# A change to a kernel

A Trainium2 kernel in raw Bass. Each change is traced through the code before it is run; then its result is given, and at the end why.

## The inputs

From the reference program:

~~~python
D_MODEL = 2048
BATCH = 1
SEQ = 256
DEPTH = 1
ATTN_HEAD_DIM = 64
D_ATTN = D_MODEL // 2
N_ATTN_HEADS = D_ATTN // ATTN_HEAD_DIM
ROT_DIM = ATTN_HEAD_DIM // 4
ROPE_THETA = 500000.0
DILATED_PATTERNS = ((128, 1), (512, 4), (2048, 16))
ATTN_BLOCK = 128
SSM_HEAD_DIM = 64
D_SSM = D_MODEL // 2
N_SSM_HEADS = D_SSM // SSM_HEAD_DIM
SSM_GROUPS = 4
SSM_STATE = 128
CONV_WIDTH = 4
SSD_CHUNK = 128
D_CONV = D_SSM + 2 * SSM_GROUPS * SSM_STATE
DT_MIN = 1e-3
DT_MAX = 1e-1
D_MIX = D_ATTN + D_SSM
D_IN = 3 * D_ATTN + D_SSM + D_CONV + N_SSM_HEADS
N_MEM = 256
N_CROSS_HEADS = 4
CROSS_HEAD_DIM = 128
D_CROSS = N_CROSS_HEADS * CROSS_HEAD_DIM
D_FF = 4 * D_MODEL
EPS = 1e-6
PLE_DIM = 256
RMS_EPS = 1e-6
N_HEADS = 16
QK_NOPE_DIM = 128
QK_ROPE_DIM = 64
V_HEAD_DIM = 128
QK_HEAD_DIM = QK_NOPE_DIM + QK_ROPE_DIM
Q_LORA_RANK = 768
KV_LORA_RANK = 512
ROPE_THETA_2 = 10000.0
Q_BLOCK = 128
D_RNN = D_MODEL
RNN_BLOCKS = 16
RNN_BLOCK_DIM = D_RNN // RNN_BLOCKS
LRU_C = 8.0
def setup_inputs(seed=0):
    out = dict(first_inputs(seed))
    for name, value in second_inputs(seed + 1).items():
        if name != "x":
            out[name + "_2"] = value
    return out
def setup_inputs(seed=0):
    import zlib
    import numpy as np
    out = dict(_drawn_inputs(seed))
    spreads = {}
    factors = {'g_q': 4.307,
     'g_k': 3.848,
     'g_attn_out': 3.756,
     'conv_b': 3.072,
     'g_ssm_out': 4.007,
     'g_cross': 8.0,
     'g_mem': 8.0,
     'g_cq': 8.0,
     'g_ck': 8.0,
     'g_mlp': 2.855,
     'b_gate_2': 62.296,
     'q_norm_2': 8.0,
     'kv_norm_2': 5.996,
     'conv_b_2': 41.584,
     'b_rg_a_2': 200.0,
     'b_rg_x_2': 64.0,
     'ple_norm_2': 200.0,
     'w_rg_a_2': 64.0,
     'w_rg_x_2': 7.306,
     'lru_lambda_2': 60.336,
     'ffn_norm_2': 8.0,
     'w_peer_q_2': 4.476,
     'peer_subkeys_2': 4.473,
     'peer_u_2': 4.93,
     'peer_v_2': 4.438,
     'p_2': 6.385,
     'w_ple_gate_2': 8.0,
     'w_ple_proj_2': 6.396}
    for name, (base, spread) in spreads.items():
        noise = np.random.default_rng([zlib.crc32(name.encode()), seed]).standard_normal(out[name].shape)
        drawn = base * np.exp(spread * noise) if base else spread * noise
        out[name] = jnp.asarray(drawn.astype(out[name].dtype))
    for name, factor in factors.items():
        out[name] = (out[name] * factor).astype(out[name].dtype)
    return out
~~~

## The kernel

This version passes the check below. Parts that the changes do not touch are left out, as marked.

~~~python
from contextlib import ExitStack
import numpy as np
import concourse.bass as bass
from concourse import mybir
F32 = mybir.dt.float32
U32 = mybir.dt.uint32
I32 = mybir.dt.int32
R32 = mybir.dt.float32r
ALU = mybir.AluOpType
ACT = mybir.ActivationFunctionType
AXX = mybir.AxisListType.X
NEG = -1e30
# ... lines 13 to 15 left out
NRAW = 5
NPAIR = 4
# ... lines 18 to 35 left out
class Queue:
    def __init__(self, sem, chain):
        self.sem, self.chain, self.n, self.ops, self.seen = sem, chain, 0, [], {}
    def wait(self, toks):
        for t in toks:
            if t is None:
                continue
            if isinstance(t, list):
                self.wait(t)
                continue
            sem, v, key = t
            if self.seen.get(key, 0) < v:
                self.seen[key] = v
                self.ops.append((0, sem, v))
    def __call__(self, fn, *toks, inc=True):
        self.wait(toks)
        if self.chain and self.n:
            self.wait([self.tok()])
        self.ops.append((1, fn, inc))
        if inc:
            self.n += 1
        return self.tok()
    def tok(self):
        return (self.sem, self.n, id(self))
    def play(self, eng):
        for kind, a, b in self.ops:
            if kind == 0:
                eng.wait_ge(a, b)
            elif kind == 1:
                ins = a(eng)
                if b:
                    ins.then_inc(self.sem, 1)
# ... lines 68 to 70 left out
class Slot:
    def __init__(self, ap, sem):
        self.ap, self.sem, self.n, self.free = ap, sem, 0, None
        SLOTS.append(self)
    def fill(self, q, fn, *toks):
        q.wait([self.free, *toks])
        self.n += 16
        q.ops.append((2, fn, self.sem))
        return (self.sem, self.n, id(self))
class Bank:
    def __init__(self, ap):
        self.ap, self.free = ap, None
class Ring:
    def __init__(self, items):
        self.items, self.at = items, 0
    def next(self):
        self.at += 1
        return self.items[(self.at - 1) % len(self.items)]
def step(g):
    if g is not None:
        try:
            next(g)
        except StopIteration:
            pass
def drain(g):
    for _ in g:
        pass
def pipeline(gens):
    live = []
    gens = list(gens)
    while gens or live:
        if gens:
            live.append(gens.pop(0))
        for g in list(live):
            try:
                next(g)
# ... lines 107 to 109 left out
def twice(g):
    for _ in g:
        step(g)
        yield
def build(nc, A, out):
    ctx = ExitStack()
    with ctx:
        def sb(name, shape, dt=F32):
            return ctx.enter_context(nc.sbuf_tensor(name, shape, dt))
        def sem(name):
            return ctx.enter_context(nc.semaphore(name))
# ... lines 121 to 126 left out
        with nc.sbuf_tensor("BIG", [128, 20480], F32) as BIG:
            pass
        BIGR = sb("BIGR", [128, 20480], R32)
        RAW = sb("RAW", [128, NRAW, UNIT])
        HL = sb("HL", [128, NPAIR, 2, UNIT], R32)
# ... lines 132 to 134 left out
        TMP = sb("TMP", [128, 2, 1024])
# ... lines 136 to 140 left out
        PS = [ctx.enter_context(nc.psum_tensor(f"ps{i}", [128, 512], F32)) for i in range(8)]
# ... lines 142 to 147 left out
        PE = Queue(sem("s_pe"), False)
        V = Queue(sem("s_v"), True)
        S = Queue(sem("s_a"), True)
        G = Queue(sem("s_g"), True)
        SP = Queue(sem("s_sp"), False)
        raws = Ring([Slot(RAW[:, i, :], sem(f"s_w{i}")) for i in range(NRAW)])
        pairs = Ring([Bank(HL[:, i, :, :]) for i in range(NPAIR)])
        dense_banks = Ring([Bank(PS[i][:, :]) for i in range(3)])
        norm_bank = Bank(PS[3][:, :])
        score_banks = Ring([Bank(PS[4][:, :]), Bank(PS[5][:, :])])
        tr_bank = Bank(PS[6][:, :])
        out_bank = Bank(PS[7][:, :])
        tmp_free = [None, None]
# ... lines 161 to 167 left out
        def mm(o, l, r, start, stop, *toks, inc=False):
            return PE(lambda e: e.matmul(o, l, r, start=start, stop=stop, skip_group_check=True), *toks, inc=inc)
        def tr(o, i, *toks, inc=False):
            k = i.shape[0]
            return PE(lambda e: e.transpose(o, i, con("ident")[0:k, 0:k]), *toks, inc=inc)
        def act(o, i, f, *toks, bias=0.0, scale=1.0, acc=None):
            if acc is not None:
                return S(lambda e: e.activation(o, i, f, bias=bias, scale=scale, accum_out=acc), *toks)
            return S(lambda e: e.activation(o, i, f, bias=bias, scale=scale), *toks)
        def scopy(o, i, *toks):
            return S(lambda e: e.copy(o, i), *toks)
        def ts(o, i, s1, s2, op0, op1, *toks):
            if s2 is None:
                return V(lambda e: e.tensor_scalar(o, i, s1, None, op0), *toks)
            return V(lambda e: e.tensor_scalar(o, i, s1, s2, op0, op1), *toks)
        def tt(o, a, b, op, *toks):
            return V(lambda e: e.tensor_tensor(o, a, b, op), *toks)
# ... lines 185 to 190 left out
        def load(dst, src, name, q=None):
            s = Slot(dst, sem(name))
            return s.fill(q or S, lambda e: e.dma_start(dst, src))
        t_con = load(CON[:, :], A["consts"], "s_con")
        t_vec = load(VEC[:, :], A["vecs"], "s_vec")
        XQ = [Slot(X[:, 4 * i:4 * i + 4, :], sem(f"s_x{i}")) for i in range(4)]
        t_x = [q.fill(S, lambda e, i=i, q=q: e.dma_start(q.ap, A["xT"][:, 4 * i:4 * i + 4, :])) for i, q in enumerate(XQ)]
# ... lines 198 to 204 stand in the diff
            a = scopy(hi, src, toks, war)
            return tt(lo, src, hi.bitcast(F32), ALU.subtract, a)
        class Act:
            def __init__(self, hi, lo):
                self.hi, self.lo, self.tok = hi, lo, [None] * hi.shape[1]
            def cut(self, src, c0, n, toks, war=None):
                t = split(src, self.hi[:, c0:c0 + n, :], self.lo[:, c0:c0 + n, :], toks, war)
                for c in range(c0, c0 + n):
                    self.tok[c] = t
                return t
        def hs_act():
# ... lines 216 to 242 stand in the diff
            return p, t
        def products(o, p, w0, a, k, first, last, *toks, end=False):
            wh, wl = p.ap[:, 0, w0:w0 + 128], p.ap[:, 1, w0:w0 + 128]
            mm(o, wh, a.hi[:, k, :], first, False, a.tok[k], *toks)
            mm(o, wh, a.lo[:, k, :], False, False)
            return mm(o, wl, a.hi[:, k, :], False, last, inc=end)
        def dense(n, K, cw, a, evac, bg=None, parts=1):
            c = 0
            for _ in range(n):
# ... lines 252 to 254 left out
                for u in range(parts):
                    p, t = take(K * cw)
                    for j in range(cw // 128):
                        if u == 0:
                            b = dense_banks.next()
                        x, k0 = (a[u], 0) if isinstance(a, list) else (a, u * K)
                        for k in range(K):
                            last = products(b.ap[:, 0:T], p, k * cw + j * 128, x, k0 + k, u == 0 and k == 0,
                                            u == parts - 1 and k == K - 1, t, b.free, end=(k == K - 1))
# ... lines 264 to 267 left out
                    step(bg)
            return last
        def dense_tok(n, K, cw, a, evac, bg=None, parts=1):
            for c in range(n):
                bs = [dense_banks.next() for _ in range(2)]
                for u in range(parts):
                    p, t = take(K * cw)
                    for i, b in enumerate(bs):
                        o = b.ap[:, 0:cw]
                        for k in range(K):
                            wh, wl = p.ap[:, 0, k * cw:k * cw + cw], p.ap[:, 1, k * cw:k * cw + cw]
                            xh, xl = [x[:, u * K + k, i * 128:i * 128 + 128] for x in (a.hi, a.lo)]
                            end = u == parts - 1 and k == K - 1
                            mm(o, xh, wh, u == 0 and k == 0, False, t, b.free, a.tok[u * K + k])
                            mm(o, xh, wl, False, False)
                            last = mm(o, xl, wh, False, end, inc=(k == K - 1))
# ... lines 284 to 286 left out
                    step(bg)
            return last
        class Squares:
            def __init__(self, nch):
                self.nch, self.n, self.todo = nch, 0, []
            def add(self, src, m, *toks):
                i = tmp_at[0] % 2
                tmp_at[0] += 1
                sq = TMP[:, i, 0:m * T].rearrange("p (c t) -> p c t", t=T)
                a = act(sq, src, ACT.Square, *toks, tmp_free[i])
                self.todo.append((i, sq, m, a))
            def flush(self):
                for i, sq, m, a in self.todo:
                    for k in range(m):
                        self.last = mm(norm_bank.ap[:, 0:T], con("ones"), sq[:, k, :], self.n == 0,
                                       self.n == self.nch - 1, a, norm_bank.free, inc=(k == m - 1))
                        self.n += 1
                    tmp_free[i] = self.last
# ... lines 305 to 313 left out
        def sums(src, nch, toks):
            sq = Squares(nch)
            for c0 in range(0, nch, 4):
                m = min(4, nch - c0)
                sq.add(src[:, c0:c0 + m, :], m, toks if len(toks) < nch else toks[c0:c0 + m])
                yield
                sq.flush()
            return sq
        def rms_steps(src, nch, dst, gain, n, toks, war=None, sq=None, keep=None, d0=0, scale=None):
            R = scale
            if R is None:
                if sq is None:
                    sq = yield from sums(src, nch, toks)
                sq.flush()
# ... lines 328 to 330 left out
                rstd(sq.last, R, n, rs_free[r])
            c0 = 0
            while c0 < nch:
                m = min(1 if c0 == 0 else 3 if c0 == 1 else 4, nch - c0)
                if keep is None:
# ... lines 336 to 338 left out
                for c in range(m):
                    t = stt(buf[:, c, :], src[:, c0 + c, :], gain(c0 + c), R, ALU.mult, ALU.mult, toks,
                            war if i is None else tmp_free[i])
                if scale is None:
                    rs_free[r] = t
                t = dst.cut(buf[:, 0:m, :], d0 + c0, m, t, war)
                if i is not None:
                    tmp_free[i] = t
# ... lines 347 to 351 left out
        def head_rstd(src, nch, per, n, toks, dst):
            rows = nch * per
            name, w = ("sel2", 30) if per == 2 else ("sel1", 3)
            sel = con(name)
            bk = score_banks.next()
            for c0 in range(0, nch, 4):
                i = tmp_at[0] % 2
                tmp_at[0] += 1
                sq = TMP[:, i, :].rearrange("p (c t) -> p c t", t=T)
                a = act(sq, src[:, c0:c0 + 4, :], ACT.Square, toks, tmp_free[i])
                for k in range(4):
                    c = c0 + k
                    p = mm(bk.ap[0:rows, 0:T], sel[:, w - per * c:w - per * c + rows], sq[:, k, :],
                           c == 0, c == nch - 1, a, bk.free, inc=(k == 3))
                tmp_free[i] = p
            a = act(dst, bk.ap[0:rows, 0:T], ACT.Sqrt, p, bias=con("eps")[0:rows, :], scale=1.0 / n)
            bk.free = a
            return recip(dst, dst, a)
        class Normed:
            def __init__(self, gain, war, a=None):
                self.a, self.gain, self.war = a or hs_act(), gain, war
                self.late, self.n, self.todo, self.free = [], 0, [], [list(tmp_free)] * 8
            def add(self, c, tok, m=1):
                for j in range(c, c + m):
                    hi = act(self.a.hi[:, j, :], X[:, j, :], ACT.Identity, tok, self.war, scale=vec(self.gain, j))
                    self.low()
                    self.late.append((j, hi))
                while len(self.todo) > 2 or sum(q[2] for q in self.todo) + m > 8:
                    self.flush()
                s = c % 8
                sq = TMP[:, s // 4, s % 4 * T:(s % 4 + m) * T].rearrange("p (c t) -> p c t", t=T)
                self.todo.append((s, sq, m, act(sq, X[:, c:c + m, :], ACT.Square, tok, self.free[s:s + m])))
            def flush(self):
                s, sq, m, a = self.todo.pop(0)
                for k in range(m):
                    self.n += 1
                    self.last = mm(norm_bank.ap[:, 0:T], con("ones"), sq[:, k, :], self.n == 1, self.n == 16, a,
                                   norm_bank.free, inc=(k == m - 1))
                for k in range(s, s + m):
                    self.free[k] = self.last
            def low(self):
                for c, hi in self.late:
                    self.a.tok[c] = stt(self.a.lo[:, c, :], X[:, c, :], vec(self.gain, c),
                                        self.a.hi[:, c, :].bitcast(F32), ALU.mult, ALU.subtract, hi, self.war)
                self.late = []
            def done(self):
                self.low()
                while self.todo:
                    self.flush()
                tmp_free[0] = tmp_free[1] = self.last
# ... lines 402 to 404 left out
        def scaled(o, ps, *toks):
            return tt(o, ps, RX, ALU.mult, *toks)
        def columns(row, c0):
            for i in range(2):
                p = tr(tr_bank.ap[:, i * 128:i * 128 + 128], row[:, i * 128:i * 128 + 128], V.tok(), tr_bank.free,
                       inc=(i == 1))
            tr_bank.free = vcopy(SM[:, c0:c0 + 2], tr_bank.ap[:, 0:256:128], p)
            return tr_bank.free
        def residual(c, ps, tok):
            xt[c] = tt(X[:, c, :], X[:, c, :], ps, ALU.add, tok)
            xn[0].add(c, xt[c])
            return xt[c]
        def residual_only(c, ps, tok):
            xt[c] = tt(X[:, c, :], X[:, c, :], ps, ALU.add, tok)
            return xt[c]
        xt = [t_x[c // 4] for c in range(16)]
        def softmax_head(P, PT, den, score, scale, mask, causal, vl, o, otok, ahead=2):
            b = score_banks.next()
            t = score(b.ap, b.free)
            if mask is not None:
# ... lines 425 to 432 left out
            else:
                V(lambda e: e.tensor_reduce(den[:, 0:2], b.ap.rearrange("p (a k) -> p a k", a=2), AXX, ALU.max,
                                            negate=True), t)
                m = ts(den[:, 0:2], den[:, 0:2], scale, None, ALU.mult, None)
                for i in range(2):
# ... lines 438 to 448 stand in the diff
                t = tr(tr_bank.ap[:, n * 128:n * 128 + 128], P.ap[:, i * T + k * 128:i * T + k * 128 + 128],
                       v, tr_bank.free, inc=(n == len(blocks) - 1))
            P.free = t
            w = 128 * len(blocks)
            a = scopy(PT.ap[:, 0:w], tr_bank.ap[:, 0:w], t, PT.free)
# ... lines 454 to 457 left out
            mm(ob, vl(0), PT.ap[:, 0:T], True, False, a, out_bank.free, otok)
            if causal:
                t = mm(out_bank.ap[lo:lo + hi, 128:T], vl(1), PT.ap[:, T:T + 128], False, True, inc=True)
            else:
                t = mm(ob, vl(1), PT.ap[:, T:2 * T], False, True, inc=True)
            PT.free = t
            out_bank.free = scopy(o, ob, t)
            yield
        class Buf:
            def __init__(self, ap):
# ... lines 468 to 476 stand in the diff
        QT, KT = chunks(0, 8), chunks(2048, 8)
        QK = chunks(0, 16)
        VT = big(4096, 2048).rearrange("p (i d) -> p i d", i=2)
        Z = chunks(6144, 8)
        XBC = chunks(8192, 16)
        XST = big(12288, 2048).rearrange("p (i d) -> p i d", i=2)
        BT = big(14336, 512)
# ... lines 484 to 489 stand in the diff
                ANG = CS1[:, j, :]
                KK = RS[:, 1, :]
                ts(ANG, POS, con("invf"), None, ALU.mult, None)
                ts(KK, ANG, float(np.float32(1 / (2 * np.pi))), ph, ALU.mult, ALU.add, rs_free[1])
                ts(KK, KK, 12582912.0, None, ALU.add, None)
                yield
                ts(KK, KK, 12582912.0, None, ALU.subtract, None)
# ... lines 497 to 509 left out
        def evac_qk(c, ps, tok):
            qkt[c] = scaled(QK[:, c, :], ps, tok, t_posr[0])
            return qkt[c]
        g_an = angles()
        next(g_an)
# ... lines 515 to 517 left out
        def norm_rope():
# ... lines 519 to 521 left out
            for c in range(16):
                b = score_banks.next()
                for j in range(2):
                    t = mm(b.ap[64 * j:64 * j + 64, 0:T], con("ident")[0:32, 2 * c + j:2 * c + j + 1].to_broadcast([32, 64]),
                           rb, True, True, t_r, b.free, inc=(j == 1))
# ... lines 527 to 531 left out
                b = score_banks.next()
                p = mm(b.ap[:, 0:T], con("rot1"), QK[:, c, :], True, True, t, b.free, inc=True)
                rt = TMP[:, 1, 0:T]
                t = tt(rt, b.ap[:, 0:T], CS1[:, 1, :], ALU.mult, p, t_cs[0], tmp_free[1])
                b.free = t
                tt(QK[:, c, :], QK[:, c, :], CS1[:, 0, :], ALU.mult, p)
                qkr[c] = tt(QK[:, c, :], QK[:, c, :], rt, ALU.add)
# ... lines 539 to 545 stand in the diff
            t_rm[0] = columns(KEEP[:, 0, :], 291)
            yield
        def before():
            yield from norm_rope()
            yield from mem_sums()
# ... lines 551 to 559 left out
        def attn(h):
            c, lo = h // 2, 64 * (h % 2)
            q, k = QK[lo:lo + 64, c, :], QK[lo:lo + 64, 8 + c, :]
            def score(b, free):
                for i in range(2):
                    t = mm(b[:, i * T:i * T + T], q[:, i * 128:i * 128 + 128], k, True, True,
                           qkr[c], qkr[8 + c], free, inc=(i == 1))
                return t
            den = SM[:, 256 + 8 * (h % 4):264 + 8 * (h % 4)]
            yield from softmax_head(AP_[h % 4], APT[0], den, score, 1.0, con("mask"), True,
                                    lambda kt: VT[:, kt, h * 64:h * 64 + 64], q, t_v[0], 3)
            atok[c] = S.tok()
        DT = GT[0:16, :]
        t_dt = [None]
        def evac_dt(c, ps, tok):
            t = tt(DT, ps[0:16, :], RX[0:16, :], ALU.mult, tok)
# ... lines 576 to 582 left out
        def log1p_exp(x, m, y, z, p, tok):
            ts(m, x, 0.0, None, ALU.max, None, tok)
            ts(y, x, -1.0, None, ALU.mult, None)
            t = tt(y, x, y, ALU.min)
# ... lines 587 to 589 left out
            tt(y, y, z, ALU.mult)
            tt(z, y, y, ALU.mult)
# ... lines 592 to 608 left out
        def ssd_pre():
            xx = [TMP[0:16, i, j * T:j * T + T] for i in range(2) for j in range(2)]
            V.wait([tmp_free[0], tmp_free[1]])
            t = log1p_exp(DT, *xx, t_dt[0])
            tmp_free[0] = tmp_free[1] = t
# ... lines 614 to 624 left out
            for src, dst in ((ACS, ACT_), (DT, DTT)):
                for i in range(2):
                    p = tr(tr_bank.ap[:, i * 16:i * 16 + 16], src[:, i * 128:i * 128 + 128], t, tr_bank.free,
                           inc=(i == 1))
# ... lines 629 to 632 left out
        def ssd_b():
            while t_xbc[11] is None:
                yield
            yield
            for g in range(4):
                p = tr(tr_bank.ap[:, g * 128:g * 128 + 128], XBC[:, 8 + g, 0:128], t_xbc[11], tr_bank.free, inc=(g == 3))
            tr_bank.free = t_bt[0] = vcopy(BT, tr_bank.ap[:, :], p)
            yield
        def ssd_x(c0):
            while t_xbc[c0] is None or t_xbc[15] is None:
                yield
            yield
            for i in range(2):
                for c in range(c0, c0 + 4):
                    p = tr(tr_bank.ap[:, (c - c0) * 128:(c - c0) * 128 + 128], XBC[:, c, i * 128:i * 128 + 128],
                           t_xbc[c], tr_bank.free, inc=(c == c0 + 3))
# ... lines 649 to 652 left out
        def ssd_head(h):
            g, c, lo = h // 4, h // 2, 64 * (h % 2)
            Bg, Cg = XBC[:, 8 + g, :], XBC[:, 12 + g, :]
            if h % 4 == 0:
                sb_ = score_banks.next()
                for i in range(2):
                    p = mm(sb_.ap[:, i * 128:i * 128 + 128], Bg[:, i * 128:i * 128 + 128],
                           Cg[:, i * 128:i * 128 + 128], True, True, sb_.free, t_xbc[8 + g], t_xbc[12 + g], inc=(i == 1))
                sb_.free = cbt[0] = tt(CB, sb_.ap[:, 0:T].rearrange("p (i l) -> p i l", i=2),
                                       con("triu").unsqueeze(1).to_broadcast([128, 2, 128]), ALU.mult, p)
            k, ecs = h % 2, ECS[h % 3]
            sb_ = score_banks.next()
            p = mm(sb_.ap[:, 0:T], con("ident")[0:16, h:h + 1].to_broadcast([16, 128]), ACS, True, True,
                   sb_.free, t_acs[0], inc=True)
            E_ = EE[k]
            for i in range(2):
                t = ts(E_[:, i * 128:i * 128 + 128], sb_.ap[:, i * 128:i * 128 + 128], ACT_[:, i, h:h + 1], 0.0,
                       ALU.subtract, ALU.min, p)
# ... lines 671 to 679 left out
            t = tt(ecs.ap, ecs.ap, Cg[:, 128:T], ALU.mult, t_xbc[12 + g])
            yield
            p = mm(tr_bank.ap[:, 0:64], BT[:, g * 128:g * 128 + 128], XW.ap, True, True, t_xw, t_bt[0], tr_bank.free, inc=True)
            XW.free = p
            a = scopy(PV.ap, tr_bank.ap[:, 0:64], p, PV.free)
# ... lines 685 to 688 left out
            mm(ob[:, 0:128], xs[:, 0, :], WW[k].ap[:, 0:128], True, True, t, t_xst[0], out_bank.free)
            mm(ob[:, 128:T], xs[:, 1, :], WW[k].ap[:, 128:T], True, False)
            p = mm(ob[:, 128:T], PV.ap, ecs.ap, False, True, a, inc=True)
# ... lines 692 to 695 left out
            sst[c] = tt(Z[lo:lo + 64, c, :], Z[lo:lo + 64, c, :], y, ALU.mult, t_zs[c])
            yield
        def head_norm(src, toks, g):
# ... lines 699 to 701 left out
            for c in range(4):
                b = score_banks.next()
                t = mm(b.ap[:, 0:T], con("ident")[0:4, c:c + 1].to_broadcast([4, 128]), rb, True, True, t_r, b.free,
                       inc=True)
# ... lines 706 to 710 left out
        def mixers():
            yield from g_nr
            yield from ssd_pre()
            APT[0].free = [tmp_free[0], tmp_free[1]]
            yield from pipeline(attn(h) for h in range(16))
            tmp_free[1] = [tmp_free[1], APT[0].free]
            t_attn[0] = [PE.tok(), S.tok()]
            yield from rms_steps(QT, 8, mxa, lambda c: vec("g_attn", c), 1024, t_attn, t_attn)
            yield from ssd_b()
            yield from ssd_x(0)
            yield from pipeline(ssd_head(h) for h in range(8))
            yield from ssd_x(4)
            while t_memcut[0] is None:
                yield
            yield from pipeline([ssm_norm(0), *(ssd_head(h) for h in range(8, 12)), ssm_norm(1),
                                 *(ssd_head(h) for h in range(12, 16)), ssm_norm(2)])
            yield from ssm_norm(3)
        t_ckn = [None]
        def ssm_norm(g):
            yield from rms_steps(Z[:, 2 * g:2 * g + 2, :], 2, mxs, lambda c: vec("g_ssm", 2 * g + c), 256,
                                 [sst[2 * g + 1]], t_memcut, d0=2 * g)
        g_bg = mixers()
        def evac_z(c, ps, tok):
            t = scaled(Z[:, c, :], ps, tok)
# ... lines 735 to 741 left out
        def conv(dst, ps, w, b, tok):
            t_ps = scaled(CX, ps, tok)
# ... lines 744 to 757 left out
        late = []
        for c in range(17):
            if c < 16:
                late.append(act(mh.hi[:, c, :], MEM[:, c, :], ACT.Identity, t_mem, t_hfree, scale=vec("g_mem", c)))
            if c:
                mh.tok[c - 1] = stt(mh.lo[:, c - 1, :], MEM[:, c - 1, :], vec("g_mem", c - 1),
                                    mh.hi[:, c - 1, :].bitcast(F32), ALU.mult, ALU.subtract, late[c - 1], t_hfree)
        t_memcut[0] = V.tok()
        assert t_attn[0] is not None
        def evac_ck(c, ps, tok):
            ckt[c] = tt(CK[:, c, :], ps, KEEP[:, 0, :], ALU.mult, tok, t_attn[0])
# ... lines 769 to 784 left out
        def evac_cq(c, ps, tok):
            cqt[0] = scaled(CQ[:, c, :], ps, tok)
# ... lines 787 to 793 left out
        def cross(h):
            def score(b, free):
                for i in range(2):
                    t = mm(b[:, i * T:i * T + T], CQ[:, h, i * 128:i * 128 + 128], CK[:, h, :], True, True,
                           t_cqn, t_ckn[0], free, inc=(i == 1))
                return t
            den = SM[:, 256 + 8 * (h % 4):264 + 8 * (h % 4)]
            yield from softmax_head(CP[h % 3], CPT, den, score, 128.0 ** -0.5, None, False,
                                    lambda kt: CV[:, kt, h * 128:h * 128 + 128], CQ[:, h, :], t_cv[0])
            cot[h] = S.tok()
# ... lines 804 to 811 left out
        t_cfree = [PE.tok(), V.tok(), S.tok()]
        def evac_up(c, ps, tok):
            i, buf = tmp()
            t = stt(buf[:, 0, :], ps, 0.0, RX, ALU.max, ALU.mult, tok, tmp_free[i])
            a = act(buf[:, 1, :], buf[:, 0, :], ACT.Square, t)
            tmp_free[i] = hid.cut(buf[:, 1:2, :], c, 1, a, t_cfree)
# ... lines 818 to 829 left out
        t_bfree = PE.tok()
        t_rg = Slot(WRG, sem("s_rg")).fill(SP, lambda e: e.dma_start(WRG, A["w_rg"]), t_bfree)
        TRIG = Slot(CS1[:, :, :], sem("s_trig"))
        t_trig = TRIG.fill(SP, lambda e: e.dma_start(CS1[:, :, :], A["trig2"]), qkr[15])
        MASK = Slot(con("mask"), sem("s_mask"))
        t_mask = MASK.fill(SP, lambda e: e.dma_start(con("mask"), A["mask2"]), atok[7])
# ... lines 836 to 843 left out
        def evac_low(c, ps, tok):
            c2t[c] = scaled(LOW[:, c, :], ps, tok, t_bfree)
# ... lines 846 to 849 left out
        def evac_xr(c, ps, tok):
            V.wait([t_bfree])
# ... lines 852 to 856 left out
        def rglru():
            t_prev = None
            for c0 in range(0, 16, 4):
                while xrt[c0 + 3] is None:
                    yield
                yield
                for j in range(4):
                    c = c0 + j
                    bk = score_banks.next()
                    mm(bk.ap[:, 0:T], WRG[:, c * 128:c * 128 + 128], XR[:, c, :], True, True, t_rg, xrt[c], bk.free)
                    p = mm(bk.ap[:, T:2 * T], WRG[:, 2048 + c * 128:2048 + c * 128 + 128], XR[:, c, :], True, True,
                           inc=True)
# ... lines 869 to 876 stand in the diff
                yield
                sq = TMP[:, 1, :].rearrange("p (c t) -> p c t", t=T)
# ... lines 879 to 888 stand in the diff
                    t_prev = ytk[c0 + j] = V.tok()
                yield
        g_rg = rglru()
        dense(16, 8, 128, hn, evac_xr, g_rg, parts=2)
        ym = [None] * 16
        def evac_yr(c, ps, tok):
            v = scaled(YR[:, c, :], ps, tok, t_bfree)
            if c % 4 == 3:
                while ytk[c] is None:
                    next(g_rg)
                a = act(YR[:, c - 3:c + 1, :], YR[:, c - 3:c + 1, :], ACT.Gelu_apprx_tanh, v)
                t = tt(YR[:, c - 3:c + 1, :], YR[:, c - 3:c + 1, :], XR[:, c - 3:c + 1, :], ALU.mult, a, ytk[c])
# ... lines 901 to 905 left out
        def evac_gate(G_, o):
            def evac(c, ps, tok):
                t = scaled(G_[:, c, :], ps, tok, t_wrg, ym[15])
# ... lines 909 to 918 left out
        def rope2(buf, tok):
            bk = score_banks.next()
            p = mm(bk.ap[:, 0:T], con("rot2"), buf, True, True, tok, bk.free, inc=True)
            rt = TMP[:, 1, 0:T]
            t = tt(rt, bk.ap[:, 0:T], CS1[:, 1, :], ALU.mult, p, tmp_free[1], t_trig)
            bk.free = t
            tt(buf, buf, CS1[:, 0, :], ALU.mult, p)
            t = tt(buf, buf, rt, ALU.add)
            tmp_free[1] = t
# ... lines 928 to 931 left out
        def low_norms():
            yield from rms_steps(C_Q, 6, cqs, lambda c: vec("q_norm", c), 768, [c2t[10]], t_yfree)
            yield from rms_steps(CKV, 4, cks, lambda c: vec("kv_norm", c), 512, [c2t[10]], V.tok())
            t_kr[0] = rope2(KR[:, 0, :], c2t[10])
        xo = [None]
        def evac_yo(c, ps, tok):
            xo[0] = tt(XR[:, c, :], GR[:, c, :], ps, ALU.mult, tok, gtok[16 + c])
# ... lines 939 to 948 left out
        def evac_uq(c, ps, tok):
            if c < 16:
                qt2[c] = scopy(QN[:, c, :], ps, tok, xo[0])
                return qt2[c]
            qt2[c] = scopy(QP[:, c - 16, :], ps, tok, t_yo)
# ... lines 954 to 956 left out
        def evac_k2(c, ps, tok):
            if c % 2 == 0:
                qpt[c // 2] = rope2(QP[:, c // 2, :], qt2[16 + c // 2])
            k2t[c] = scopy(K2[:, c, :], ps, tok, t_yo)
# ... lines 961 to 963 left out
        def evac_v2(i, c0, n, ps, tok):
            v2t[0] = scopy(V2[i][:, c0:c0 + n], ps, tok, t_yo, t_uq)
# ... lines 966 to 971 left out
        def mla(h):
            lo = 64 * (h % 2)
            def score(b, free):
                for i in range(2):
                    mm(b[:, i * T:i * T + T], QN[:, h, i * 128:i * 128 + 128], K2[:, h, :], True, False,
                       qt2[h], k2t[h], free, v2t[0])
                    t = mm(b[:, i * T:i * T + T], QP[lo:lo + 64, h // 2, i * 128:i * 128 + 128],
                           KR[lo:lo + 64, 0, :], False, True, qpt[h // 2], t_kr[0], inc=(i == 1))
                return t
            if h < 3:
                MP[h].free = t_ckfree
                V.wait([t_mask])
            if h == 0:
                MPT.free = tmp_free[0]
            den = SM[:, 256 + 8 * (h % 4):264 + 8 * (h % 4)]
            yield from softmax_head(MP[h % 3], MPT, den, score, 192.0 ** -0.5, con("mask"), True,
                                    lambda kt: V2[kt][:, h * 128:h * 128 + 128], QN[:, h, :], v2t[0])
            mot[h] = S.tok()
        g_ml = pipeline(mla(h) for h in range(16))
        drain(g_ml)
        tmp_free[0] = MPT.free
# ... lines 993 to 998 left out
        def evac_ao(c, ps, tok):
            t = tt(GA_[:, c, :], GA_[:, c, :], ps, ALU.mult, tok, gtok[c])
            tt(XR[:, c, :], XR[:, c, :], GA_[:, c, :], ALU.add)
# ... lines 1002 to 1006 left out
        t_bfree = PE.tok()
        HN = big(0, 4096).rearrange("p (i d) -> p i d", i=2)
        SC = big(4096, 4096).rearrange("p (i c n) -> p i c n", i=2, c=16)
        ACC = HF[:, 1, :].rearrange("p (i d) -> p i d", i=2)
        PQ = chunks(8192, 8)
        SK = big(10240, 2048)
        HK = chunks(14336, 16)
        t_sk = Slot(SK, sem("s_sk")).fill(SP, lambda e: e.dma_start(SK, A["subkeys"]), t_bfree, V.tok())
# ... lines 1015 to 1028 stand in the diff
                    yield
            for i in range(2):
                for c0 in range(0, 16, 4):
                    for c in range(c0, c0 + 4):
                        p = tr(tr_bank.ap[:, (c - c0) * 128:(c - c0) * 128 + 128], HK[:, c, i * 128:i * 128 + 128],
                               tr_bank.free, t_hk, inc=(c == c0 + 3))
                    tr_bank.free = t_hn[i] = scopy(HN[:, i, c0 * 128:c0 * 128 + 512], tr_bank.ap, p, t_mixfree)
                    if c0 % 8:
# ... lines 1037 to 1053 stand in the diff
        TOPI = RT[:, 32:64].bitcast(U32).rearrange("p (c k) -> p c k", k=16)
        TOPF = RT[:, 64:96].rearrange("p (c k) -> p c k", k=16)
        BV, BI, PI = RT[:, 96:112], RT[:, 112:128].bitcast(U32), RT[:, 128:144].bitcast(U32)
        PF, I1, I2 = RT[:, 144:160], RT[:, 160:176], RT[:, 176:192]
        CAND, EQ = RT[:, 256:512], RT[:, 512:768].rearrange("p (k j) -> p k j", j=16)
# ... lines 1059 to 1062 left out
        def top16(vals, v16, i16):
            V(lambda e: e.max(v16[:, 0:8], vals))
            V(lambda e: e.max_index(i16[:, 0:8], v16[:, 0:8], vals))
            yield
            V(lambda e: e.match_replace(vals, v16[:, 0:8], vals, -3e38))
            V(lambda e: e.max(v16[:, 8:16], vals))
# ... lines 1069 to 1077 stand in the diff
            tt(CAND.rearrange("p (a b) -> p a b", a=16), TOPV[:, 0, :].unsqueeze(2).to_broadcast([128, 16, 16]),
               TOPV[:, 1, :].unsqueeze(1).to_broadcast([128, 16, 16]), ALU.add)
            yield
            yield from top16(CAND, BV, BI)
            for half, dst in ((0, I1), (1, I2)):
# ... lines 1083 to 1087 left out
                tt(EQ, con("iota").unsqueeze(1).to_broadcast([128, 16, 16]),
                   PF.unsqueeze(2).to_broadcast([128, 16, 16]), ALU.is_equal)
                yield
                tt(EQ, EQ, TOPF[:, half, :].unsqueeze(1).to_broadcast([128, 16, 16]), ALU.mult)
# ... lines 1092 to 1094 left out
            ts(GA[:, i, 16 * h:16 * h + 16], BV, BV[:, 0:1], None, ALU.subtract, None)
            ext[i][h] = vcopy(EX[:, i, 16 * h:16 * h + 16], I1)
        def gather(table, i, k):
            s = gs.next()
            t = s.fill(G, lambda e, s=s: e.indirect_dma_start(
                out=s.ap, out_offset=None, in_=table,
                in_offset=bass.IndirectOffsetOnAxis(ap=EX[:, i, k:k + 1], axis=0)), ext[i][k // 16])
            return s, t
        def dot(i, k):
            s, t = gather(A["peer_u"], i, k)
# ... lines 1105 to 1111 stand in the diff
            for k in range(16 * h, 16 * h + 16):
                s, t = gather(A["peer_v"], i, k)
                if k == 0:
                    t = ts(ACC[:, i, :], s.ap, GA[:, i, 0:1], None, ALU.mult, None, t, t_hfree)
                else:
                    t = stt(ACC[:, i, :], s.ap, GA[:, i, k:k + 1], ACC[:, i, :], ALU.mult, ALU.add, t)
                s.free = acct[i] = t
                yield
        def part(i, h):
            n = 384 + 2 * (8 * i + h)
            return GA[:, i, 16 * h:16 * h + 16], DOT[:, i, 16 * h:16 * h + 16], SM[:, n:n + 2]
# ... lines 1123 to 1131 stand in the diff
                g, d, den = part(i, h)
                a = act(g, g, ACT.Exp, ext[i][h], acc=den[:, 0:1])
                for k in range(16):
                    dot(i, 16 * h + k)
                    if not late[0] or k % 4:
                        step(routes)
                    yield
                t = act(d, d, ACT.Gelu_apprx_tanh, V.tok())
                while late[0] and ready:
                    for n, _ in enumerate(values(*ready.pop(0))):
                        if n % 2:
                            step(routes)
                        yield
                recip(den[:, 1:2], den[:, 0:1], a)
                ready.append((i, h, t))
            for head in ready:
                yield from values(*head)
# ... lines 1149 to 1157 stand in the diff
        t_hfree = dense(16, 8, 128, hp, evac_pq, beside(), parts=2)
        drain(g_sc)
        t_pqfree = [PE.tok(), S.tok()]
        late[0] = True
        PTF = HF[:, 0, 3072:3584].rearrange("p (c t) -> p c t", t=T)
        PRJ = chunks(8192, 16)
        t_p = Slot(PTF, sem("s_p")).fill(SP, lambda e: e.dma_start(PTF, A["pT"]), t_hfree)
        def evac_pr(c, ps, tok):
            return scopy(PRJ[:, c, :], ps, tok, t_pqfree)
# ... lines 1167 to 1171 left out
        for n, _ in enumerate(g_ex):
# ... lines 1173 to 1175 left out
        for c0 in range(0, 16, 2):
            bk = score_banks.next()
            for c in range(c0, c0 + 2):
                for i in range(2):
                    p = tr(bk.ap[:, (c - c0) * T + i * 128:(c - c0) * T + i * 128 + 128],
                           ACC[:, i, c * 128:c * 128 + 128], bk.free, acct[i], inc=(c == c0 + 1 and i == 1))
            t = tt(X[:, c0:c0 + 2, :], X[:, c0:c0 + 2, :], bk.ap.rearrange("p (c t) -> p c t", t=T), ALU.add, p)
            xt[c0] = xt[c0 + 1] = bk.free = t
            xn[0].add(c0, t, 2)
        hg = xn[0].done()
        def evac_pg(c, ps, tok):
            t = scaled(GT[:, :], ps, tok)
            a = act(GT[:, :], GT[:, :], ACT.Sigmoid, t)
            tt(PRJ[:, c, :], PRJ[:, c, :], GT[:, :], ALU.mult, a)
            xt[c] = tt(X[:, c, :], X[:, c, :], PRJ[:, c, :], ALU.add)
            sq.flush()
            sq.add(X[:, c:c + 1, :], 1, xt[c])
            return t
        sq = Squares(16)
        dense(16, 8, 128, hg, evac_pg, parts=2)
        assert taken[0] == len(STREAM)
        sq.flush()
        a = act(RS[:, 0, :], norm_bank.ap[:, 0:T], ACT.Sqrt, sq.last, rs_free[0], bias=con("eps"), scale=1.0 / 2048)
# ... lines 1199 to 1201 left out
        so = [Slot(None, sem(f"s_out{i}")) for i in range(4)]
        for c in range(16):
            t = stt(OUT[:, c, :], X[:, c, :], vec("final_norm", c), RS[:, 0, :], ALU.mult, ALU.mult, V.tok())
            if c % 4 == 3:
                outs.append(so[c // 4].fill(SP, lambda e, c=c: e.dma_start(out[:, c - 3:c + 1, :],
                                                                          OUT[:, c - 3:c + 1, :]), t))
        SP.wait(outs)
        block = ctx.enter_context(nc.Block())
        @block.sync
        def _(e):
            SP.play(e)
        @block.gpsimd
        def _(e):
            G.play(e)
        @block.scalar
        def _(e):
            S.play(e)
        @block.vector
        def _(e):
            V.play(e)
        @block.tensor
        def _(e):
# ... lines 1224 to 1262 left out
def kernel(**inp):
    import concourse.bacc as _bacc
    from concourse.bass_utils import run_bass_kernel_spmd as _run
# ... lines 1266 to 1285 left out
    ar = {
        "xT": actT(a["x"][0]), "memT": actT(a["mem"][0]), "positions": np.ascontiguousarray(a["positions"][0]),
# ... lines 1288 to 1344 left out
~~~

## The check

Each version is built for the chip and then run in the instruction-level simulator with its race detector on. The run must end, and the outputs must be finite and agree with the reference within bounds. A version can fail by a data race, a semaphore race, a deadlock, NaN or inf, wrong values, a read of memory that it has not written, or a refusal by the build. The simulator fills memory that was never written with NaN and refuses most reads of bytes that still belong to an earlier tile.

## Change 1, to the kernel above

~~~diff
--- before.py
+++ after.py
@@ -198,7 +198,7 @@
         POSI = big(0, T).bitcast(I32)
         t_pos = load(POSI, A["positions"].partition_broadcast(128), "s_pos")
         MEM = chunks(16384, 16)
-        t_mem = load(MEM, A["memT"], "s_mem")
+        MEMQ, t_mem = Slot(MEM, sem("s_mem")), [None]
         for q in (PE, V, S):
             q.wait([t_con, t_vec])
         def split(src, hi, lo, toks, war=None):
@@ -216,27 +216,31 @@
             return Act(*[HS[:, j, :].rearrange("p (c t) -> p c t", t=T) for j in range(2)])
         def bigr(o, n):
             return BIGR[:, o:o + n * T].rearrange("p (c t) -> p c t", t=T)
-        loaded, cut_ = [], []
+        loaded, high, cut_ = [], [], []
         def load_unit():
             if len(loaded) < len(STREAM):
                 u = STREAM[len(loaded)]
                 s = raws.next()
                 n = u.shape[1]
                 loaded.append((s, n, s.fill(SP, lambda e: e.dma_start(s.ap[:, 0:n], u))))
-        def cut_unit():
-            if len(cut_) < len(loaded):
-                s, n, t = loaded[len(cut_)]
-                p = pairs.next()
-                s.free = split(s.ap[:, 0:n], p.ap[:, 0, 0:n], p.ap[:, 1, 0:n], t, p.free)
-                cut_.append((p, n, s.free))
+        def high_unit():
+            s, n, t = loaded[len(high)]
+            p = pairs.next()
+            high.append((s, n, p, scopy(p.ap[:, 0, 0:n], s.ap[:, 0:n], t, p.free)))
+        def low_unit():
+            s, n, p, t = high[len(cut_)]
+            s.free = tt(p.ap[:, 1, 0:n], s.ap[:, 0:n], p.ap[:, 0, 0:n].bitcast(F32), ALU.subtract, t)
+            cut_.append((p, n, s.free))
         taken = [0]
         def take(n):
-            while len(cut_) <= min(taken[0] + NPAIR - 1, len(STREAM) - 1):
-                if len(loaded) == len(cut_):
-                    load_unit()
-                cut_unit()
-            while len(loaded) < min(len(cut_) + NRAW, len(STREAM)):
+            end = len(STREAM)
+            while len(high) < min(taken[0] + NPAIR - 1, end):
+                high_unit()
+            while len(cut_) < min(taken[0] + NPAIR - 1, end):
+                low_unit()
                 load_unit()
+            if len(high) < min(taken[0] + NPAIR, end):
+                high_unit()
             p, m, t = cut_[taken[0]]
             assert m == n, (taken[0], m, n)
             taken[0] += 1
@@ -438,11 +442,12 @@
                     a = act(P.ap[:, i * T:i * T + T], b.ap[:, i * T:i * T + T], ACT.Exp, m, P.free,
                             bias=den[:, i:i + 1], scale=scale, acc=den[:, 2 + i:3 + i])
                 b.free = a
+            yield
             recip(den[:, 4:6], den[:, 2:4], a)
             for i in range(2):
                 n = 128 if causal and i == 0 else T
                 v = ts(P.ap[:, i * T:i * T + n], P.ap[:, i * T:i * T + n], den[:, 4 + i:5 + i], None, ALU.mult, None)
-            for _ in range(ahead):
+            for _ in range(ahead - 1):
                 yield
             blocks = [(0, 0), (1, 0), (1, 1)] if causal else [(0, 0), (1, 0), (0, 1), (1, 1)]
             for n, (i, k) in enumerate(blocks):
@@ -468,9 +473,12 @@
                 self.ap, self.free = ap, None
         STREAM = [A[n][i] for n, c in ORDER for i in range(c)]
         h1 = Normed("g_mix", None)
-        while len(cut_) < NPAIR:
+        for _ in range(NRAW):
             load_unit()
-            cut_unit()
+        for _ in range(2):
+            high_unit()
+            low_unit()
+            load_unit()
         for c in range(0, 16, 4):
             h1.add(c, t_x[c // 4], 4)
         h1 = h1.done()
@@ -484,6 +492,7 @@
         t_posr = [None]
         t_cs = [None]
         def angles():
+            t_mem[0] = MEMQ.fill(S, lambda e: e.dma_start(MEM, A["memT"]))
             POS = GT[:, :]
             t_posr[0] = vcopy(POS, POSI, t_pos)
             for j, ph in enumerate((0.25, 0.0)):
@@ -539,7 +548,7 @@
                 tmp_free[1] = qkr[c]
                 yield
         def mem_sums():
-            sq = yield from sums(MEM, 16, [t_mem])
+            sq = yield from sums(MEM, 16, t_mem)
             rstd(sq.last, KEEP[:, 0, :], 2048)
             yield
             yield
@@ -869,8 +878,8 @@
                     a = act(RA[:, j, :], bk.ap[:, 0:T], ACT.Sigmoid, p, t_prev, bias=vec("b_a", c))
                     a = act(RI[:, j, :], bk.ap[:, T:2 * T], ACT.Sigmoid, p, bias=vec("b_x", c))
                     bk.free = a
+                    yield
                     t = ts(RA[:, j, :], RA[:, j, :], NSP[:, c:c + 1], None, ALU.mult, None, a)
-                    yield
                 t = tt(RI, RI, XR[:, c0:c0 + 4, :], ALU.mult)
                 a = act(RM, RA, ACT.Tanh, t, tmp_free[0], scale=-1.0)
                 a = act(RA, RA, ACT.Exp, t)
@@ -879,10 +888,10 @@
                 tt(sq, RA, RA, ALU.mult, a, tmp_free[1])
                 t = tmp_free[1] = stt(RM, sq, 1.0, RM, ALU.add, ALU.mult)
                 a = act(RM, RM, ACT.Sqrt, t)
+                yield
                 V(lambda e: e.memset(RM[:, :, 0:1], 1.0), a)
                 t = tt(RI, RI, RM, ALU.mult)
                 tmp_free[0] = t
-                yield
                 for j in range(4):
                     V(lambda e, j=j, c=c0 + j: e.tensor_tensor_scan(XR[:, c, :], RA[:, j, :], RI[:, j, :], 0.0,
                                                                    ALU.mult, ALU.add), p)
@@ -1015,14 +1024,14 @@
         hp = xn[0].done()
         t_mixfree = V.tok()
         pqt = [None] * 16
-        sct = [[None] * 4, [None] * 4]
-        t_sc = [None] * 4
+        sct = [[None] * 8, [None] * 8]
+        t_sc = [None] * 8
         t_hn = [None, None]
         def evac_pq(c, ps, tok):
-            pqt[c] = scaled(PQ[:, c % 8, :], ps, tok, t_bfree, t_sc[c // 4 - 2] if c >= 8 else None)
+            pqt[c] = scaled(PQ[:, c % 8, :], ps, tok, t_bfree, t_sc[c // 2 - 4] if c >= 8 else None)
             return pqt[c]
         gs = Ring([Slot(big(12288 + 2048 * i, 2048), sem(f"s_r{i}")) for i in range(4)])
-        def scoring():
+        def rows():
             for c in range(16):
                 t_hk = stt(HK[:, c, :], X[:, c, :], vec("ffn_norm", c), RX, ALU.mult, ALU.mult, t_bfree)
                 if c % 4 == 3:
@@ -1037,17 +1046,21 @@
                         yield
             for s in gs.items:
                 s.free = [p, t_mixfree]
-            for g in range(4):
-                while pqt[4 * g + 3] is None:
+            rowed[0] = True
+        def scoring():
+            for h in range(8):
+                while pqt[2 * h + 1] is None:
                     yield
+                bk = score_banks.next()
                 for i in range(2):
-                    bk = score_banks.next()
-                    for j in range(4):
-                        c = 4 * g + j
-                        t_sc[g] = mm(bk.ap[:, j * 128:j * 128 + 128], PQ[:, c % 8, i * 128:i * 128 + 128],
-                                     SK[:, c * 128:c * 128 + 128], True, True, pqt[c], t_sk, bk.free, inc=(j == 3))
-                    sct[i][g] = bk.free = scopy(SC[:, i, 4 * g:4 * g + 4, :].rearrange("p c n -> p (c n)"), bk.ap,
-                                                t_sc[g], t_mixfree)
+                    for c in (2 * h, 2 * h + 1):
+                        o = i * 256 + c % 2 * 128
+                        t_sc[h] = mm(bk.ap[:, o:o + 128], PQ[:, c % 8, i * 128:i * 128 + 128],
+                                     SK[:, c * 128:c * 128 + 128], True, True, pqt[c], t_sk, bk.free,
+                                     inc=(i == 1 and c % 2 == 1))
+                bk.free = scopy(SC[:, :, 2 * h:2 * h + 2, :], bk.ap.rearrange("p (i c n) -> p i c n", i=2, c=2),
+                                t_sc[h], t_mixfree)
+                sct[0][h] = sct[1][h] = bk.free
                 yield
         RT = TMP[:, 0, :]
         TOPV = RT[:, 0:32].rearrange("p (c k) -> p c k", k=16)
@@ -1069,9 +1082,9 @@
             V(lambda e: e.max_index(i16[:, 8:16], v16[:, 8:16], vals))
             yield
         def route(i, h):
-            while sct[i][h // 2] is None:
-                yield
-            V.wait([sct[i][h // 2], tmp_free[0]])
+            while sct[i][h] is None:
+                yield
+            V.wait([sct[i][h], tmp_free[0]])
             for half in range(2):
                 yield from top16(SC[:, i, 2 * h + half, :], TOPV[:, half, :], TOPI[:, half, :])
             vcopy(TOPF, TOPI)
@@ -1105,7 +1118,7 @@
             s.free = V(lambda e: e.tensor_tensor_reduce(
                 s.ap, s.ap, HN[:, i, :], 1.0, 0.0, ALU.mult, ALU.add, DOT[:, i, k:k + 1]), t, t_hn[i])
         acct = [None, None]
-        late = [False]
+        late, rowed = [False], [False]
         def values(i, h, t):
             g, d, den = part(i, h)
             stt(g, g, den[:, 1:2], d, ALU.mult, ALU.mult, t)
@@ -1123,9 +1136,11 @@
         def experts():
             work = [(i, h) for h in range(8) for i in range(2)]
             routes, ready = chain(work), []
+            while not rowed[0]:
+                yield
             for i, h in work:
                 while ext[i][h] is None:
-                    if sct[i][h // 2] is None:
+                    if sct[i][h] is None:
                         yield
                     else:
                         step(routes)
@@ -1149,9 +1164,11 @@
         def chain(work):
             for i, h in work:
                 yield from route(i, h)
-        g_sc, g_ex = scoring(), experts()
+        g_row, g_sc, g_ex = rows(), scoring(), experts()
         def beside():
             while True:
+                step(g_row)
+                step(g_row)
                 step(g_sc)
                 step(g_ex)
                 yield
~~~

### Trace

1. Diff by hunk.
- MEM: `load(MEM, ...)` becomes `MEMQ, t_mem = Slot(MEM, sem("s_mem")), [None]`, filled later.
- Weight stream: `cut_unit` splits into `high_unit` (ScalarE, HL half 0) and `low_unit` (VectorE, HL half 1), with a new `take`. RAW has 5 slots, HL 4 pairs.
- `softmax_head`: one yield moves ahead of `recip`; `ahead - 1` remain.
- Prologue: five loads, then two rounds of high, low, load.
- `angles`: issues the MEM DMA on S.
- `mem_sums`: passes `t_mem`, not `[t_mem]`.
- `rglru`: two yields move (RA, RM, RI).
- `sct`, `t_sc`: 4 entries become 8; `evac_pq` index changes; `rows` is separated from `scoring`; one bank per head.
- `route`, `experts`: index `sct[i][h]`; flag `rowed`.
- `beside`: steps `g_row` twice.

2. MEM. Is there a read before the DMA, or a None token? The fill is the first statement of `angles`, so it runs at `next(g_an)`, right after creation and before any yield. `mem_sums` runs in `before()`, whose definition comes later, and the `mh` cuts later still. `sums` tests `len(toks) < nch`, 1 < 16, and passes the list on; `Queue.wait` recurses with `isinstance(t, list)`. In the `mh` cut, `t_mem` is again a list holding (s_mem, 16, key). The lambda looks up `MEM` when played; no printed line rebinds that name. Semaphore s_mem has one filler and reaches 16 once, the full count the Trainium skill requires for a DMA to have landed. Closed by the recursion in `wait`.

3. Stream prologue. Five `load_unit` calls fill RAW 0..4 with `free` None. Round 0: high(0) into pair 0, low(0) sets RAW 0's `free`, and load 5 goes to RAW 0 waiting on that VectorE token. Round 1 likewise with load 6 to RAW 1. State: loaded 7, high 2, cut 2.

4. `take`, first trips. taken=0: high to 3 (pair 2), low(2), load 7 into RAW 2, freed by low(2); then high(3) into pair 3. It returns `cut_[0]`. taken=1: high is already 4, low(3), load 8 into RAW 3; then high(4) into pair 0. Is pair 0 still being read by unit 0's matmuls? Before the change, unit 4 was also cut at taken=1, with the same `p.free`; the line that sets `p.free` sits in left-out lines of `dense`, but its timing relative to this call is unchanged. `high_unit` passes `p.free` to `scopy`.

5. `low_unit` waits only on the ScalarE token. Can its write to half 1 race with `wl` reads by PE? That ScalarE copy waited for `p.free`, and its completion increment follows the PE reads, so the order is transitive. `s.free` is the VectorE token, which follows the ScalarE read of RAW; the refill is therefore behind both readers. PE waits on `cut_`'s third field, that VectorE token, which covers both halves.

6. Middle and end of the stream. At taken=t, high covers t+3 and low covers t+2, and loaded = cut + 5, so `loaded[len(high)]` exists. At taken=end-1 both limits are `end`; `load_unit` becomes a no-op; `cut_[end-1]` exists. The unit order is unchanged, so `assert m == n` holds. Each wait names a token already emitted, so no cycle between SP, S, V and PE arises here.

7. `softmax_head`. Does a ring entry get reused within the moved yield? For `attn`, ahead is 3: exp, yield, normalise, two yields, transposes; three yields in all, as before. Head h+4 shares `AP_[h % 4]` and `den`, and starts at round h+4, while head h normalises and transposes earlier (lines 425 to 432 are left out but unchanged). For `cross` and `mla`, ahead is 2, the ring of P is 3, and `den` is 4; P's transposes come two yields after exp, before head h+3 starts. `recip` waits `a`, the last exp with its accumulator; S is chained, so both row sums are done. `b.free = a` is set before the yield. Closed.

8. `rglru`, first move. After both sigmoids, yield, then `ts(RA[:, j, :], ..., a)`. `a` is local, and for j=3 it is the last S token, so the following `tt(RI, RI, XR...)` on chained VectorE is behind all eight sigmoids. Yields per group are still four in that loop.

9. `rglru`, second move. RM is tied to `tmp_free[0]`, now stale across the yield after `Sqrt`. Could other work take TMP row 0 meanwhile? Only the dense loop with `evac_xr` or `evac_yr` runs between steps; printed parts of those use YR, XR and no TMP, while 852 to 856 and 901 to 905 are left out. RM was already live across the yield that stands after `act(RA, RA, ACT.Exp, t)` with the same stale token, so the same kinds of callers already meet it. `memset` waits `a`; `tt(RI, RI, RM)` follows on the chain; the scans wait `p`. No printed line shows a conflict.

10. PQ reuse. `evac_pq(8)` writes chunk 0 and waits `t_sc[0]`; is that None when emitted? `step(bg)` stands inside `for u in range(parts)`, two steps per output chunk. Scoring for head 0 needs `pqt[1]` and is emitted at a step soon after that evacuation; head 1 after `pqt[3]`, head 3 after `pqt[7]`. Chunks 8 and 9 index `8//2-4 = 0`, 10 and 11 index 1, 14 and 15 index 3, the heads that read PQ 0,1, 2,3 and 6,7. For c=8, `t_sc[0]` was set many steps before. Heads 4..7 then read the second contents after their own `pqt`. Closed.

11. Bank use in scoring. Columns o = i*256 + (c%2)*128 give 0, 128, 256, 384: 512 fp32, one bank. Every matmul has start and stop true, so although `first_mm` clears the bank's bits, no data is lost, as the Trainium skill's PSUM page states. Only the fourth increments, and its returned token is what `scopy` awaits. The view `(i c n)` matches o; destination `SC[:, :, 2h:2h+2, :]` is [128,2,2,128], partition plus three dims, legal for ScalarE. `bk.free` precedes the next use. SC's earlier users: `t_mixfree` and, through `pqt`, `t_bfree` are awaited.

12. `rows`. Its yields are four, plus the ones at `if c0 % 8`; two steps per call finish it within a handful of dense steps. HK, `tr_bank`, HN waits are unchanged; `t_hk` and `p` are locals. `s.free = [p, t_mixfree]` must exist before gathers overwrite HK's bytes (slots at 14336 and 16384), and `t_hn` before `dot`. Scoring no longer follows rows, so head 0's scores can be ready first. `while not rowed[0]: yield` stands before all of `experts`, and the flag is set after both. Closed.

13. Routing. Can `experts` spin for ever at build time? It steps `routes` only when `sct[i][h]` is set; `routes` walks the same `work` order, so any item it waits on at or before (i,h) already has its scores. `sct[0][h]` and `sct[1][h]` are set together. `V.wait` takes that S token before `top16` edits SC. `values` still runs only once `late[0]` is set, after `t_hfree`. `drain(g_sc)` still precedes `t_pqfree` and PRJ's reuse of PQ and SK.

14. Weighing. No printed line gives a fault. The riskiest new access is the gather into bytes of HK while scoring runs independently of `rows`; `while not rowed[0]` with `s.free = [p, t_mixfree]` closes it. The remaining doubt is RM across its second yield, whose neighbours are partly left out. The forecast is a pass.

Verdict before the run: it passes the check (chance of passing: 90 in 100).

### Result

The version passed the check.

## Why change 1 passed

A near version failed with a data race:

~~~text
RaceCondition: Single-core race (core 0)
WRITE(BIG) without proper synchronization with prior op WRITE(BIG) that updates s_r0 to 16, but this WRITE only waited on s_r0 >= 0. Both are SDMA packets (numbered per (queue, engine) ring, over the whole run, in the order their producers registered them): prior is packets on SWDGE queue 0 (qPoolDynamic) engines 0,1,2,3,4,5,6,7,8,9,10,11,12,13,14,15 (#0 on engine 0); current is packets on SWDGE queue 0 (qPoolDynamic) engines 0,1,2,3,4,5,6,7,8,9,10,11,12,13,14,15 (#4 on engine 0): same ring (engine 0), but no packet from #0 up to (not including) #4 carries DMB or WB, and a bit on the later pac [cut]
[cut]
~~~

From that version to this one:

~~~diff
--- before.py
+++ after.py
@@ -1047,4 +1047,5 @@
             for s in gs.items:
                 s.free = [p, t_mixfree]
+            rowed[0] = True
         def scoring():
             for h in range(8):
@@ -1118,5 +1119,5 @@
                 s.ap, s.ap, HN[:, i, :], 1.0, 0.0, ALU.mult, ALU.add, DOT[:, i, k:k + 1]), t, t_hn[i])
         acct = [None, None]
-        late = [False]
+        late, rowed = [False], [False]
         def values(i, h, t):
             g, d, den = part(i, h)
@@ -1136,5 +1137,5 @@
             work = [(i, h) for h in range(8) for i in range(2)]
             routes, ready = chain(work), []
-            while t_hn[1] is None:
+            while not rowed[0]:
                 yield
             for i, h in work:
~~~

The risky place is the handover of the `gs` slots. `rows()` ends with `s.free = [p, t_mixfree]`, a plain assignment. A gather issued earlier would go out unguarded, and the token its `dot` stored in `s.free` would then be overwritten.

`rows()` yields four times at `c % 4 == 3` and four times at `if c0 % 8`. Its ninth step finishes it, the first step of the fifth `beside()` call. `t_hn[1]` is already set at the end of the fourth call, when head 0's scores can be ready: `pqt[1]` comes with the second chunk, also two calls each.

The near version's `while t_hn[1] is None` therefore opens one call early. `dot(0, 0)` takes slot 0 and stores its VectorE token, and `rows()` then replaces it. The fifth gather is back on slot 0 and waits on nothing about the first. The message fits: packets #0 and #4, an update of `s_r0` to 16, a wait of only `s_r0 >= 0`. The call count is read from the code.

`rowed[0] = True` stands after that assignment, and `while not rowed[0]` holds every gather until then. The slot-reuse rule is the code's own `fill`, which waits on `self.free`; the message reports a WRITE(BIG) without proper synchronization with the prior WRITE(BIG), since `self.free` no longer held the `dot` token.

The trace in hindsight. The forecast was right. Step 12 decided it: it chose the right gate and the right assignment. Its reason was incomplete. It named the overwriting of HK's bytes by early gathers, but not the loss of the `dot` token when `rows()` assigns `s.free` late, which the near run's message shows. 

Steps 4 and 9 rested partly on left-out lines: the setting of `p.free` in `dense`, and the other users of TMP row 0 while RM is live. Step 7's count of rounds also assumes no further yield in the left-out softmax lines before the transposes. The pass settles these for the simulator's check; a run on a chip is not run.

To carry over. When a generator that initialises ring slots' `free` tokens is split from the work that uses the slots, check that the gate opens only after that assignment, since a late one also erases tokens already stored there.
